# A change to a kernel

A Trainium2 kernel in Tile. Each change is traced through the code before it is run; then its result is given, and at the end why.

## The inputs

From the reference program:

~~~python
D_MODEL = 1024
BATCH = 1
SEQ = 1024
DEPTH = 1
DEC_BATCH = 8
DEC_SEQ = 4
PAST_LEN = 8192
PAGE_SIZE = 128
M_HEADS = 16
M_HEAD_DIM = 64
M_INNER = M_HEADS * M_HEAD_DIM
M_GROUPS = 4
M_STATE = 128
M_CONV = 4
M_CONV_DIM = M_INNER + 2 * M_GROUPS * M_STATE
M_CHUNK = 64
M_DT_MIN = 0.001
M_DT_MAX = 0.1
H_HEADS = 8
H_KEY = 128
H_VAL = 128
H_QK = H_HEADS * H_KEY
H_INNER = H_HEADS * H_VAL
H_CHUNK = 32
D_FF = 2816
ALPHA = (2.0 * DEPTH) ** 0.25
BETA = (8.0 * DEPTH) ** -0.25
EPS = 1e-5
F32 = jnp.float32
_IN_SIZES = (M_INNER, M_CONV_DIM, M_HEADS, H_QK, H_QK, H_INNER, H_INNER, D_MODEL, D_MODEL)
IN_COLS = sum(_IN_SIZES)
kernel_name = 'hybrid_ssd_hgrn2_macaron_deepnorm_step'
_first_inputs = setup_inputs
_narrow_inputs = setup_inputs
~~~

The reference program's inputs, by name, type and shape:

~~~text
x_prompt: float32 [1, 1024, 1024]
x_sample: float32 [8, 4, 1024]
state_conv: float32 [1, 8, 3, 2048]
state_ssm: float32 [1, 8, 16, 64, 128]
state_hgrn: float32 [1, 8, 8, 128, 128]
ffn1_w_gate: float32 [1, 1024, 2816]
ffn1_w_up: float32 [1, 1024, 2816]
ffn1_w_down: float32 [1, 2816, 1024]
ln1_g: float32 [1, 1024]
ln1_b: float32 [1, 1024]
w_in: float32 [1, 1024, 9232]
conv_w: float32 [1, 4, 2048]
conv_b: float32 [1, 2048]
dt_bias: float32 [1, 16]
a_log: float32 [1, 16]
d_skip: float32 [1, 16]
m_norm_w: float32 [1, 1024]
w_m_out: float32 [1, 1024, 1024]
hgrn_lb_param: float32 [2, 1024]
h_norm_w: float32 [1, 1024]
w_h_out: float32 [1, 1024, 1024]
w_o: float32 [1, 1024, 1024]
ln2_g: float32 [1, 1024]
ln2_b: float32 [1, 1024]
ffn2_w_gate: float32 [1, 1024, 2816]
ffn2_w_up: float32 [1, 1024, 2816]
ffn2_w_down: float32 [1, 2816, 1024]
ln3_g: float32 [1, 1024]
ln3_b: float32 [1, 1024]
~~~

## The kernel

This version passes the check below. Parts that the changes do not touch are left out, as marked.

~~~python
from collections import deque
from contextlib import ExitStack
import numpy as np
import concourse.bacc as bacc
import concourse.bass as bass
import concourse.tile as tile
from concourse import mybir
from concourse.bass_utils import run_bass_kernel_spmd
F32 = mybir.dt.float32
F32R = mybir.dt.float32r
U32 = mybir.dt.uint32
I32 = mybir.dt.int32
AF = mybir.ActivationFunctionType
ALU = mybir.AluOpType
P = 128
T = 1056
NT = 1024
CH = [(0, 384), (384, 384), (768, 288)]
# ... lines 19 to 24 stand in the diff
C_ID, C_TRI, C_ONE, C_MEAN, C_BD, C_SM, C_SB, C_SEL, C_SC, C_MK, C_END = 0, 128, 256, 384, 512, 640, 768, 896, 904, 1576, 1832
N_GATE_H, N_GATE_S = 4, 1
B_HGRN, B_SSD = 6.0, 7.7
def block_offset(b):
    c = 2 if b == 8 else b // 3
    return c, b * 128 - CH[c][0]
def shape_constants():
# ... lines 32 to 46 left out
    c[:, C_SC:C_SC + 672] = r
    m = np.arange(256)
    c[:, C_MK:C_END] = m % 32 // 4 == m // 32
    return c
def body(tc, I, O):
    nc = tc.nc
    V, A, G, PE = nc.vector, nc.scalar, nc.gpsimd, nc.tensor
# ... lines 54 to 68 stand in the diff
        ident = cst[:, C_ID:C_ID + P]
        tri = cst[:, C_TRI:C_TRI + P]
        ones = cst[:, C_ONE:C_ONE + P]
        omean = cst[:, C_MEAN:C_MEAN + P]
        one_col = cst[:, C_ONE:C_ONE + 1]
        mean_col = cst[:, C_MEAN:C_MEAN + 1]
        bd64 = cst[:, C_BD:C_BD + P]
        sm = cst[:, C_SM:C_SM + P]
        sb = cst[:, C_SB:C_SB + P]
        sel = cst[:, C_SEL:C_SEL + 8]
        identr = const.tile([P, P], F32R, name="identr")
        A.copy(identr, ident)
        vt = const.tile([P, 144], F32, name="vt")
        vh = const.tile([P, 144], F32, name="vh")
# ... lines 83 to 98 stand in the diff
            A.copy(dst_h, src)
            V.tensor_tensor(dst_l, src, dst_h.bitcast(F32), op=ALU.subtract)
        def load_half(srcs):
            w = raw_pool.tile([P, 544], F32, name="wraw", tag="wraw")
            n = 0
            for s, off, tot in srcs:
                if len(s.shape) == 2:
                    dma(w[:, 0:s.shape[1]], s)
                    n = s.shape[1]
                else:
                    k, f = s.shape[1], s.shape[2]
                    dma(w[:, 0:k * tot].rearrange("p (k f) -> p k f", f=tot)[:, :, off:off + f], s)
                    n = k * tot
            return w[:, 0:n]
        def split_half(w):
            n = w.shape[1]
            h = wgt_pool.tile([P, 544], F32R, name="wh", tag="wh")
            l = wgt_pool.tile([P, 544], F32R, name="wl", tag="wl")
            split(h[:, 0:n], l[:, 0:n], w)
            return h, l
        def load_cols(w, col):
            wr = w.rearrange("(k p) f -> p k f", p=P)
            return [load_half([(wr[:, 4 * i:4 * i + 4, col:col + P], 0, P)]) for i in range(2)]
        def split_cols(raws):
            hs = [split_half(r) for r in raws]
            return lambda k: tuple(t[:, (k % 4) * P:(k % 4 + 1) * P] for t in hs[k // 4])
        def col_unit(w, col):
            return split_cols(load_cols(w, col))
        def row_halves(w, t):
            return [split_half(load_half([(w[t * P:(t + 1) * P, 512 * i:512 * i + 512], 0, 512)])) for i in range(2)]
        def row_unit(w, t):
            hs = row_halves(w, t)
            return lambda m: tuple(x[:, (m % 4) * P:(m % 4 + 1) * P] for x in hs[m // 4])
        def acc3(ps, wgt, mov, first, last):
            PE.matmul(ps, lhsT=wgt[0], rhs=mov[0], start=first, stop=False)
            PE.matmul(ps, lhsT=wgt[0], rhs=mov[1], start=False, stop=False)
            PE.matmul(ps, lhsT=wgt[1], rhs=mov[0], start=False, stop=last)
# ... lines 136 to 142 stand in the diff
            for i, (off, n) in enumerate(spans(c)):
                for k, src in enumerate(srcs):
                    PE.matmul(ps[:n, i:i + 1], lhsT=src[:, off:off + n], rhs=col, start=k == 0, stop=k == len(srcs) - 1)
        def small(n):
            return tiny.tile([P, 4], F32, name=n, tag="tiny")
        def affine_sums(ps, c, a, b):
            v = small("v")
            if c == 2:
                G.memset(v, 1.0)
# ... lines 152 to 156 left out
        def rsqrt(v):
# ... lines 158 to 160 left out
            for _ in range(3):
                V.tensor_tensor(t, y, y, op=ALU.mult)
                V.scalar_tensor_tensor(t, t, -0.5, v, op0=ALU.mult, op1=ALU.mult)
                V.scalar_tensor_tensor(y, t, 1.5, y, op0=ALU.add, op1=ALU.mult)
            return y
        def spread(ps, y, c):
            for i, (off, n) in enumerate(spans(c)):
                transpose(ps[:, off:off + n], y[:n, i:i + 1].to_broadcast([n, P]), ident[:n, :n])
        queue = deque()
        def tick(cost):
            if queue:
                queue[0][0] -= cost
            while queue and queue[0][0] <= 0:
                queue.popleft()[1]()
        def flush():
            while queue:
                queue.popleft()[1]()
        def add_feature(lp, sums, c, m):
            w = CH[c][1]
            if m == 0:
                sums[c] = lp.tile([P, 384], F32, name="tot", tag="tot", bufs=3)[:, 0:w]
            elif m == 1:
                G.tensor_tensor(sums[c], RES[c][:, 0, :], RES[c][:, 1, :], op=ALU.add)
            else:
                G.tensor_tensor(sums[c], sums[c], RES[c][:, m, :], op=ALU.add)
        def layer_norm(c, lp, tot, g, b, eps, residual, costs):
            w = CH[c][1]
            r = RES[c]
            st = {}
            def center():
                ps = bank(both=True)
                PE.matmul(ps[:, 0:w], lhsT=omean, rhs=tot, start=True, stop=True)
                odd = lp.tile([P, 384], F32, name="odd", tag="tot", bufs=3)[:, 0:w]
                for k in range(8):
                    V.tensor_tensor(r[:, k, :], r[:, k, :], ps[:, 0:w], op=ALU.subtract)
                    d = (tot, odd)[k % 2]
                    q = d if k < 2 else lp.tile([P, 384], F32, name="sq", tag="sq", bufs=3)[:, 0:w]
                    A.activation(q, r[:, k, :], AF.Square)
                    if k >= 2:
                        (V, G)[k % 2].tensor_tensor(d, d, q, op=ALU.add)
                st["sq"] = [tot, odd]
            def stats():
                ps = bank(both=True)
                token_sums(ps, st["sq"], mean_col, c)
                st["r"] = rsqrt(affine_sums(ps, c, 1.0, eps))
            def output():
                ps = bank(both=True)
                spread(ps, st["r"], c)
# ... lines 209 to 304 stand in the diff
            place[key + (c,)] = n_long[0] % 22
            t = pre[key + (c,)] = dst()
            if key[0] == "q":
                A.copy(t[:, 0:w], ps)
            elif key[0] == "f":
                A.activation(t[:, 0:w], ps, AF.Tanh, scale=-0.5)
            else:
                a = scratch()[:, 0:w]
                A.activation(a, ps, AF.Tanh, scale=0.5)
                V.scalar_tensor_tensor(t[:, 0:w], a, 1.0, ps, op0=ALU.add, op1=ALU.mult)
        n_long = [0]
# ... lines 316 to 341 stand in the diff
                    dma(rows[o:o + nr, 0:P], I[nm])
                dma(rows[0:64, P:2 * P], I["conv_w"])
                ps = bank(both=True)
                transpose(ps[:, 0:80], rows[0:80, 0:P], ident[:80, :80])
# ... lines 346 to 354 stand in the diff
                    flush()
                if key not in units:
# ... lines 357 to 363 stand in the diff
        ymd = dram.tile([P, 8, T], F32, name="ymd")
        gates = [dram.tile([P, 8, T], F32, name=f"gate{i}") for i in range(2)]
        win = I["w_in"].rearrange("(k p) f -> p k f", p=P)
        long_pool = pool("long", 1, stack=early)
        with ExitStack() as st:
            wp = pool("mixw", 1, side="right", stack=st)
            cp = pool("mixc", 1, side="right", stack=st)
            def slot(n):
                return wp.tile([P, 384], F32, name=n, tag="w", bufs=16)
# ... lines 373 to 377 left out
            jobs, done, later = deque(), set(), []
# ... lines 379 to 388 left out
            def run_part():
                prepare(0)
                load(1)
                tag, _, _, parts, _, unit = jobs[0]
                cost, fn = parts.popleft()
# ... lines 394 to 403 left out
            def after(n, fn):
                later.append((state["tick"] + n, fn))
# ... lines 406 to 420 left out
            def proj_part(c, fn):
                def part(unit):
                    ps = bank()[:, 0:CH[c][1]]
                    project(ps, unit, c)
                    fn(c, ps)
# ... lines 426 to 428 left out
            def add_gate(i, m):
                def fn(c, ps):
                    o, w = CH[c]
                    s = slot("gate")[:, 0:w]
                    A.activation(s, ps, AF.Tanh, scale=0.5)
                    dma(gates[i][:, m, o:o + w], s)
# ... lines 435 to 456 left out
            def conv_part(ft):
                def fn(c, ps):
                    U = cp.tile([P, 388], F32, name="U", tag="U", bufs=2)
# ... lines 460 to 466 left out
                    else:
                        A.copy(U[:, 3:259], ps[:, 0:256])
                        us = U[:, 259:315].rearrange("p (b t) -> p b t", t=7)
# ... lines 470 to 475 left out
                    acc = slot("cacc")
# ... lines 477 to 484 left out
                    th = slot("th")
# ... lines 486 to 497 left out
            with ExitStack() as st2:
# ... lines 499 to 524 left out
                def add_v(j):
                    n = 272 if j == 0 else 256
                    def load_v():
                        hs = []
                        for i in range(4):
                            ks = slice(2 * i, 2 * i + 2)
                            s = [(win[:, ks, V0 + 256 * j:V0 + 256 * j + 256], 0, n)]
                            if j == 0:
                                s.append((win[:, ks, DT0:DT0 + 16], 256, n))
                            hs.append(load_half(s))
                        return hs
                    def part(b):
                        def fn(hs):
                            c, off = block_offset(b)
                            m = 32 if b == 8 else P
                            if b % 3 == 0:
                                vtile[j, c] = hp.tile([P, 3, 256], F32, name="v", tag="v", bufs=5)
# ... lines 542 to 548 stand in the diff
                                A.copy(v3[0:32], ps[0:32, 0:256])
                                A.copy(v3[64:96], ps[0:32, 0:256])
                                V.tensor_tensor(v3[32:64], ps[0:32, 0:256], v3[0:32].bitcast(F32), op=ALU.subtract)
                            if j == 0:
                                V.tensor_copy(dtr[:m, b, :], ps[:m, 256:272])
                        return 2.6, fn
                    add_job(("v", j), load_v, lambda rs: [split_half(r) for r in rs], [part(b) for b in range(9)])
                def add_head(h):
                    for key, base in (("f", F0), ("q", Q0), ("og", OG0)):
# ... lines 558 to 560 left out
                lft, hst, S = {}, {}, {}
# ... lines 562 to 571 left out
                def chunk_start(h, c):
# ... lines 573 to 585 left out
                    d3 = ex[:, 18:18 + nb]
# ... lines 587 to 613 left out
                def chunk_operands(h, c, m6, d6, cc):
# ... lines 615 to 617 left out
                    kd, qd, qe, ke, kq, d3, dsm = hst[h, c]
# ... lines 619 to 633 left out
                def head_block(h, b):
                    c, off = block_offset(b)
# ... lines 636 to 641 left out
                    kd, qd, qe, ke, kq, d3, dsm = hst[h, c]
                    o, ss = hst[h, c, "o"], hst[h, c, "ss"]
                    hs = slice((h % 2) * P, (h % 2 + 1) * P)
                    n = 32 if b == 8 else P
                    bs = slice(off, off + n)
# ... lines 647 to 651 left out
                    def prompt_block():
                        p1 = bank(True)
# ... lines 654 to 704 left out
                        def update(kt, b0, m, s0):
                            vx = wp.tile([P, 384], F32R, name="vx", tag="w", bufs=16)[0:96, 0:m * P].rearrange("p (b v) -> p b v", v=P)
                            G.tensor_tensor(vx, vstack[h // 2][:, hs].bitcast(F32).unsqueeze(1).to_broadcast([96, m, P]),
                                            sel[0:96, b0:b0 + m].unsqueeze(2).to_broadcast([96, m, P]), op=ALU.mult)
                            def third():
                                p5 = bank(True)
                                PE.matmul(p5[:, 0:m * P], lhsT=kt, rhs=vx.rearrange("p b v -> p (b v)"), start=True, stop=True)
                                for i in range(m):
                                    V.scalar_tensor_tensor(s0[:, i, :], s0[:, i, :], dsm[:, b0 + i:b0 + i + 1],
                                                           p5[:, i * P:(i + 1) * P], op0=ALU.mult, op1=ALU.add)
                                dma(O["new_hgrn_sample"][b0:b0 + m, h].rearrange("b k v -> k b v"), s0)
                            after(1, third)
# ... lines 717 to 731 left out
                            V.scalar_tensor_tensor(y, ps[:, 0:w], vh[:, HNW + h:HNW + h + 1], pre["og", h, c][:, 0:w],
                                                   op0=ALU.mult, op1=ALU.mult)
# ... lines 734 to 828 left out
            with ExitStack() as st2:
# ... lines 830 to 849 left out
                def group_block(g, b):
# ... lines 851 to 887 left out
                    def second():
# ... lines 889 to 896 left out
                        for j in range(2):
                            for s in range(2):
                                hh = 2 * j + s
# ... lines 900 to 933 left out
                    def sample(b0, n, j, shared):
# ... lines 935 to 943 left out
                        def first():
# ... lines 945 to 950 left out
                        def second():
# ... lines 952 to 957 left out
                            tmp = block([3, 4], "ytmp")[:, 0:n, :]
# ... lines 959 to 972 left out
                    def norm():
                        sq = slot("sq")[:, 0:w]
                        s2 = slot("s2")[:, 0:w]
# ... lines 976 to 1003 left out
                def conv_out(q):
# ... lines 1005 to 1007 left out
                    for i in range(2):
                        nv = slot("nv")
                        A.copy(nv[0:27, 0:256], ps[0:27, 256 * i:256 * i + 256])
                        cs = slice(512 * q + 256 * i, 512 * q + 256 * i + 256)
# ... lines 1012 to 1020 left out
                for g in range(4):
# ... lines 1022 to 1025 left out
                    for b in range(9):
# ... lines 1027 to 1030 left out
                        if b < 8:
                            extra.append(lambda: decay_start(g, b + 1))
                        elif g < 3:
                            extra.append(lambda: decay_start(g + 1, 0))
                        stage(B_SSD, extra)
                for _ in range(10):
                    stage(B_SSD)
                while jobs:
# ... lines 1039 to 1048 stand in the diff
                def op_slot():
                    while True:
                        t = op.tile([P, 384], F32R, name="op", tag="op")
                        n_op[0] += 1
                        if n_op[0] - 1 not in late:
                            return t
                def operand(src, w, half=False):
# ... lines 1056 to 1063 left out
                def branch(c, i, yd, wname):
# ... lines 1065 to 1067 left out
                        t = yin_pool.tile([P, 384], F32, name="yin", tag="yin")[:, 0:w]
                        dma(t, yd[:, k, o:o + w])
                        mov.append(operand(t, w))
                    for m in range(8):
# ... lines 1072 to 1074 left out
                        ps = bank(both=True)[:, 0:w]
                        for k in range(8):
                            acc3(ps, u(k), mov[k], k == 0, k == 7)
                        r = RES[c][:, m, :]
                        if i == 1:
                            V.scalar_tensor_tensor(r, g, 1.0, ps, op0=ALU.add, op1=ALU.mult)
                        else:
                            V.scalar_tensor_tensor(g, g, 1.0, ps, op0=ALU.add, op1=ALU.mult)
# ... lines 1083 to 1093 stand in the diff
                        for k in range(8):
                            acc3(ps, u(k), mov[k], k == 0, k == 7)
# ... lines 1096 to 1109 stand in the diff
            dma(gb[:, 1, :], I["ln3_b"].partition_broadcast(P))
            def finish(c, terms):
                for b in BLKS[c]:
                    n, off = 32 if b == 8 else 128, block_offset(b)[1]
                    cols = slice(CH[c][0] + off, CH[c][0] + off + n)
                    y = fp.tile([P, 1024], F32, name="yout", tag="yout", bufs=3)
                    stt = tiny.tile([P, 16], F32, name="stt", tag="stt", bufs=3)
# ... lines 1117 to 1133 left out
                    for q in range(2):
                        qs = slice(512 * q, 512 * q + 512)
                        if b == 8 and q == 0:
                            V.scalar_tensor_tensor(y[:n, qs], pss[q][:n, :], stt[:n, 12:13], gb[:n, 0, qs], op0=ALU.subtract, op1=ALU.mult)
                            V.scalar_tensor_tensor(y[:n, qs], y[:n, qs], rstd, gb[:n, 1, qs], op0=ALU.mult, op1=ALU.add)
                        else:
                            A.activation(y[:n, qs], pss[q][:n, :], AF.Identity, scale=rstd, bias=stt[:n, 14:15])
                            V.tensor_tensor(y[:n, qs], y[:n, qs], gb[:n, 0, qs], op=ALU.mult)
                            (V if b == 8 else G).tensor_tensor(y[:n, qs], y[:n, qs], gb[:n, 1, qs], op=ALU.add)
                        if b == 8:
# ... lines 1144 to 1150 stand in the diff
    "new_conv_prompt": ((3, 2048), (1, 1, 3, 2048)),
    "new_ssm_prompt": ((16, 64, 128), (1, 1, 16, 64, 128)),
    "new_hgrn_prompt": ((8, 128, 128), (1, 1, 8, 128, 128)),
    "new_conv_sample": ((24, 2048), (1, 8, 3, 2048)),
# ... lines 1155 to 1170 left out
def kernel(**inputs):
    nc = bacc.Bacc("TRN2", target_bir_lowering=False, num_devices=1)
    arrays = host_arrays(inputs)
    I = {k: nc.dram_tensor(f"in_{k}", v.shape, mybir.dt.from_np(v.dtype), kind="ExternalInput").ap()
# ... lines 1175 to 1180 left out
~~~

## The check

Each version is built for the chip and then run in the instruction-level simulator with its race detector on. The run must end, and the outputs must be finite and agree with the reference within bounds. A version can fail by a data race, a semaphore race, a deadlock, NaN or inf, wrong values, a read of memory that it has not written, or a refusal by the build. The simulator fills memory that was never written with NaN and refuses most reads of bytes that still belong to an earlier tile. Tile gives a tile its slot at its first write; tiles of one tag take their slots in the order in which the code first writes them, while other ready work may be reordered; a deadlock over slots is found when the kernel is built.

## Change 1, to the kernel above

~~~diff
--- before.py
+++ after.py
@@ -19,6 +19,11 @@
 BLKS = [[0, 1, 2], [3, 4, 5], [6, 7, 8]]
 SG = [(0, 3), (3, 3), (6, 2)]
 DFF_T = 22
+NI = 264
+FIRST = (1, 2, 6, 5, 7, 3, 4)
+STEADY = (1, 6, 2, 5, 7, 3, 4)
+COMBO = {1: "11", 2: "21", 3: "22", 4: "t4", 5: "t1", 6: "t2", 7: "t3"}
+AHEAD = 4
 ALPHA = 2.0 ** 0.25
 EPS = 1e-5
 Z0, X0, DT0, Q0, F0, V0, OG0, GM0, GH0 = 0, 1024, 3072, 3088, 4112, 5136, 6160, 7184, 8208
@@ -54,15 +59,20 @@
     dma = nc.sync.dma_start
     with ExitStack() as ctx:
         def pool(name, bufs=1, stack=ctx, **k):
-            return stack.enter_context(tc.tile_pool(name=name, bufs=bufs, **k))
+            return stack.enter_context(tc.tile_pool(name=name, bufs=bufs, reuse_waits="tile", **k))
         const = pool("const")
         tiny = pool("tiny", 12)
-        act_pool = pool("act")
+        act_pool = pool("act", 16)
         raw_pool = pool("raw", 6)
         wgt_pool = pool("wgt", 6)
-        yin_pool = pool("yin", 2)
-        dense = pool("dense", 3, space=bass.MemoryType.PSUM)
-        mixps = pool("mixps", 5, space=bass.MemoryType.PSUM)
+        banks = {}
+        bank_stack = [ExitStack()]
+        def open_banks(up):
+            bank_stack[0].close()
+            bank_stack[0] = ctx.enter_context(ExitStack())
+            banks.clear()
+            for n, bufs in (("su", 3), ("aux", 2)) if up else (("dense", 3), ("mixps", 5)):
+                banks[n] = pool(n, bufs, stack=bank_stack[0], space=bass.MemoryType.PSUM)
         dram = pool("dram", space=bass.MemoryType.DRAM)
         cst = const.tile([P, C_SC], F32, name="cst")
         dma(cst[:, 0:P], I["consts"][:, 0:P])
@@ -83,16 +93,22 @@
         RES = []
         def residual_tiles(rp):
             RES[:] = [rp.tile([P, 8, w], F32, name=f"res{c}") for c, (_, w) in enumerate(CH)]
-        XH = [act_pool.tile([P, 8, w], F32R, name=f"xh{c}") for c, (_, w) in enumerate(CH)]
-        XL = [act_pool.tile([P, 8, w], F32R, name=f"xl{c}") for c, (_, w) in enumerate(CH)]
+        def wide(name, dt=F32R):
+            return act_pool.tile([P, T], dt, name=name, tag="a")
+        XH, XL = [], []
+        def xcols(c, k):
+            o, w = CH[c]
+            return XH[k][:, o:o + w], XL[k][:, o:o + w]
         flip = [0]
         def bank(mixer=False, both=False):
+            if "aux" in banks:
+                return banks["aux"].tile([P, 512], F32, name="px", tag="px")
             if both:
                 flip[0] += 1
                 mixer = flip[0] % 8 > 2
             if mixer:
-                return mixps.tile([P, 512], F32, name="pm", tag="pm")
-            return dense.tile([P, 512], F32, name="pd", tag="pd")
+                return banks["mixps"].tile([P, 512], F32, name="pm", tag="pm")
+            return banks["dense"].tile([P, 512], F32, name="pd", tag="pd")
         def transpose(out, src, unit):
             PE.transpose(out, src, unit)
         def split(dst_h, dst_l, src):
@@ -136,7 +152,7 @@
         def project(ps, unit, c):
             w = CH[c][1]
             for k in range(8):
-                acc3(ps[:, 0:w], unit(k), (XH[c][:, k, :], XL[c][:, k, :]), k == 0, k == 7)
+                acc3(ps[:, 0:w], unit(k), xcols(c, k), k == 0, k == 7)
         def spans(c):
             return [(0, P), (P, P), (2 * P, CH[c][1] - 2 * P)]
         def token_sums(ps, srcs, col, c):
@@ -209,96 +225,206 @@
                 for k in range(8):
                     rk, gk, bk = r[:, k, :], vt[:, g + k:g + k + 1], vt[:, b + k:b + k + 1]
                     V.scalar_tensor_tensor(rk, rk, gk, ps[:, 0:w], op0=ALU.mult, op1=ALU.mult)
-                    hi, lo = XH[c][:, k, :], XL[c][:, k, :]
+                    if residual is not None:
+                        A.activation(rk, rk, AF.Identity, bias=bk)
+                        if k % 4 == 3:
+                            o = CH[c][0]
+                            dma(residual[:, k - 3:k + 1, o:o + w], r[:, k - 3:k + 1, :])
+                        continue
+                    hi, lo = xcols(c, k)
                     if k % 4 == 0:
                         A.activation(hi, rk, AF.Identity, bias=bk)
                         V.scalar_tensor_tensor(lo, rk, bk, hi.bitcast(F32), op0=ALU.add, op1=ALU.subtract)
-                        if residual:
-                            G.tensor_scalar(rk, rk, bk, None, op0=ALU.add)
                     else:
                         A.activation(rk, rk, AF.Identity, bias=bk)
                         A.copy(hi, rk)
                         G.tensor_tensor(lo, rk, hi.bitcast(F32), op=ALU.subtract)
             for cost, fn in zip(costs, (center, stats, output)):
                 queue.append([cost, fn])
-        N_LAST = 2
+        TAIL = 4
         HEAD0 = [("f", 0), ("q", 0), ("f", 1), ("q", 1), ("og", 0), ("og", 1), ("f", 2), ("q", 2), ("og", 2)]
         LN1_COST = [(3, 9, 6), (3, 9, 6), (3, 9, 6)]
         LN2_COST = [(3, 6, 6), (5, 10, 6), (1, 7, 3)]
-        def ffn(fp, wg, wu, wd, after, each=None, before=None, then=None, finish=None):
-            hid = {}
-            def up(t, cs=(0, 1, 2), before=None):
-                if before:
-                    wr = wg.rearrange("(k p) f -> p k f", p=P)
-                    hs = []
-                    for q in range(2):
-                        before(0, [q])
-                        hs.append(split_half(load_half([(wr[:, 4 * q:4 * q + 4, 0:P], 0, P)])))
-                    dma(cst[:, P:C_SC], I["consts"][:, P:C_SC])
-                    ug = lambda k: tuple(x[:, (k % 4) * P:(k % 4 + 1) * P] for x in hs[k // 4])
+        hidd = dram.tile([P, DFF_T, T], F32, name="hidd")
+        xd = [dram.tile([P, 8, T], F32, name=f"xd{i}") for i in range(2)]
+        def combo_tiles(alloc):
+            return {COMBO[m]: (alloc(f"ch{m}"), alloc(f"cl{m}")) for m in STEADY}
+        def act_combos():
+            x = combo_tiles(lambda n: act_pool.tile([P, 4, NI], F32R, name=n, tag="a"))
+            pair = [act_pool.tile([P, 2, 2, NI], F32, name=f"blk{i}", tag="a") for i in range(2)]
+            return x, pair
+        def build_combos(x, src, tmp, r):
+            ks = slice(2 * r, 2 * r + 2)
+            b11, b12, b21, b22 = src
+            d1, d3, d2, d4 = tmp
+            def half(n, v):
+                def go():
+                    hi, lo = x[n]
+                    split(hi[:, ks, :], lo[:, ks, :], v)
+                return go
+            def diff(eng, d, a, b):
+                return lambda: eng.tensor_tensor(d, a, b, op=ALU.subtract)
+            return [half("11", b11), half("21", b21), diff(V, d1, b12, b11), diff(G, d3, b22, b12), half("22", b22),
+                    diff(V, d2, b22, d1), half("t2", d2), half("t1", d1), half("t3", d3), diff(V, d4, b21, d2), half("t4", d4)]
+        def reload_combos(x, pair, store, i):
+            def loads(r):
+                def go():
+                    for kp in range(2):
+                        for s in range(2):
+                            o = (2 * i + s) * NI
+                            dma(pair[kp][:, s], store[:, 4 * kp + 2 * r:4 * kp + 2 * r + 2, o:o + NI])
+                return go
+            src = [pair[0][:, 0], pair[0][:, 1], pair[1][:, 0], pair[1][:, 1]]
+            out = []
+            for r in range(2):
+                out += [loads(r)] + build_combos(x, src, src, r)
+            return out
+        def up_phase(evp, wg, wu, XC, steps, between):
+            prods = [(s, m) for s, st in enumerate(steps) for m in (FIRST if s == 0 else STEADY)]
+            W = [dict() for _ in steps]
+            views = [w.rearrange("(k p) f -> p k f", p=P) for w in (wg, wu)]
+            sil, acc = {}, {}
+            def quarter(s, kp, ph):
+                if (kp, ph) not in W[s]:
+                    kind, t, _ = steps[s]
+                    col = (t + ph) * P
+                    W[s][kp, ph] = load_half([(views[kind][:, 4 * kp:4 * kp + 4, col:col + P], 0, P)])
+                return W[s][kp, ph]
+            def add(s, n, a, b, op):
+                t = W[s][n] = evp.tile([P, 512], F32, name="ws", tag="ws", bufs=4)
+                G.tensor_tensor(t, a, b, op=op)
+            def sums(s, m):
+                if m == 6:
+                    add(s, "s1", quarter(s, 0, 1), quarter(s, 1, 1), ALU.add)
+                    add(s, "s2", W[s]["s1"], quarter(s, 0, 0), ALU.subtract)
+                elif m == 7:
+                    add(s, "s3", quarter(s, 0, 0), quarter(s, 0, 1), ALU.subtract)
+                elif m == 3:
+                    add(s, "s4", quarter(s, 1, 0), W[s]["s2"], ALU.subtract)
+            def loads(s, m):
+                for q in {1: [(0, 0)], 6: [(0, 1), (1, 1)], 2: [(1, 0)]}.get(m, []):
+                    quarter(s, *q)
+            def halves(s, m):
+                src = {1: (0, 0), 2: (1, 0), 3: "s4", 4: (1, 1), 5: "s1", 6: "s2", 7: "s3"}[m]
+                W[s]["w", m] = split_half(W[s][src])
+            at = [0, 0, 0]
+            def advance(n):
+                for i, (fn, d) in enumerate(((loads, AHEAD + 6), (sums, AHEAD + 2), (halves, AHEAD))):
+                    while at[i] < min(n + d, len(prods)):
+                        fn(*prods[at[i]])
+                        at[i] += 1
+            def part(n):
+                return evp.tile([P, 2, NI], F32, name=n, tag="part", bufs=4)
+            def result(s, ph, tau, base, ps, ins):
+                kind, t, _ = steps[s]
+                ni = len(ins)
+                if kind == 0:
+                    g = sil[t, ph, tau, ins[0]] = evp.tile([P, 2, NI], F32, name="sil", tag="sil", bufs=5)
+                    g = g[:, 0:ni]
+                    if base is None:
+                        A.activation(g, ps, AF.Silu)
+                    else:
+                        V.tensor_tensor(g, base, ps, op=ALU.add)
+                        A.activation(g, g, AF.Silu)
                 else:
-                    ug = col_unit(wg, t * P)
-                uu = col_unit(wu, t * P)
-                if t not in hid:
-                    hid[t] = tuple(fp.tile([P, T], F32R, name=n, tag=n, bufs=3) for n in ("hh", "hl"))
-                hh, hl = hid[t]
+                    h = evp.tile([P, 2, NI], F32, name="hid", tag="hid", bufs=4)[:, 0:ni]
+                    g = sil.pop((t, ph, tau, ins[0]))[:, 0:ni]
+                    if base is None:
+                        V.tensor_tensor(h, ps, g, op=ALU.mult)
+                    else:
+                        V.tensor_tensor(h, base, ps, op=ALU.add)
+                        V.tensor_tensor(h, h, g, op=ALU.mult)
+                    o = hidd[:, t + ph, :].rearrange("p (i s c) -> p i s c", i=2, s=2)
+                    dma(o[:, ins[0]:ins[0] + ni, tau, :], h)
+            for n, (s, m) in enumerate(prods):
+                advance(n)
+                ins = steps[s][2]
+                ni = len(ins)
+                if m in (1, 6, 5, 7):
+                    acc[m] = banks["su"].tile([P, 2, 512], F32, name="ps", tag="ps")
+                ps = acc[{2: 1, 3: 5, 4: 7}.get(m, m)]
+                wh, wl = W[s].pop(("w", m))
+                for j, i in enumerate(ins):
+                    xh, xl = XC[i][COMBO[m]]
+                    o = ps[:, j, 0:NI]
+                    for k in range(4):
+                        f = m in (1, 6, 5, 7) and k == 0
+                        ws = slice(k * P, (k + 1) * P)
+                        more = m in (2, 3, 4)
+                        for q, (w, x) in enumerate(((wh, xh), (wh, xl), (wl, xh))):
+                            PE.matmul(o, lhsT=w[:, ws], rhs=x[:, k, :], start=f and q == 0, stop=k == 3 and q == 2,
+                                      skip_group_check=more)
+                v = ps[:, 0:ni, 0:NI]
+                if m == 1:
+                    acc["s1"] = part("s1")[:, 0:ni]
+                    A.copy(acc["s1"], v)
+                elif m == 6:
+                    acc["p"] = part("pp")[:, 0:ni]
+                    V.tensor_tensor(acc["p"], acc["s1"], v, op=ALU.add)
+                elif m == 2:
+                    result(s, 0, 0, None, v, ins)
+                elif m == 5:
+                    acc["q"] = part("qq")[:, 0:ni]
+                    V.tensor_tensor(acc["q"], acc["p"], v, op=ALU.add)
+                elif m == 7:
+                    result(s, 1, 1, acc["q"], v, ins)
+                elif m == 3:
+                    result(s, 0, 1, acc["p"], v, ins)
+                else:
+                    result(s, 1, 0, acc["p"], v, ins)
+                between(n, ni)
+        STEPS = [(k, t, (i,)) for i, ts in ((0, (0, 2)), (1, (0, 2))) for t in ts for k in range(2)]
+        STEPS += [(k, t, (0, 1)) for t in range(4, DFF_T, 2) for k in range(2)]
+        def run_jobs(jobs, n):
+            for _ in range(min(n, len(jobs))):
+                jobs.popleft()()
+        hid = {}
+        def load_hid(hst, f, alloc):
+            hh, hl = hid[f] = alloc("hh"), alloc("hl")
+            for i in range(2):
+                h = slice(528 * i, 528 * i + 528)
+                t = hst.tile([P, 528], F32, name="hst", tag="hst", bufs=3)
+                dma(t, hidd[:, f, h])
+                split(hh[:, h], hl[:, h], t)
+        def load_res(store):
+            for k in range(8):
+                for c, (o, w) in enumerate(CH):
+                    dma(RES[c][:, k, :], store[:, k, o:o + w])
+        def down_half(ts, us, half, cs, each=None):
+            for m in range(4 * half, 4 * half + 4):
                 for c in cs:
-                    if before and c:
-                        before(c)
-                    if c == 2 and t == 0:
-                        flush()
-                    o, w = CH[c]
-                    pg, pu = bank(both=True), bank(both=True)
-                    project(pg, ug, c)
-                    s = fp.tile([P, 384], F32, name="sil", tag="sil")[:, 0:w]
-                    A.activation(s, pg[:, 0:w], AF.Silu)
-                    tick(w * 0.0102)
-                    project(pu, uu, c)
-                    V.tensor_tensor(s, pu[:, 0:w], s, op=ALU.mult)
-                    split(hh[:, o:o + w], hl[:, o:o + w], s)
-                    tick(w * 0.0102)
-            def down(ts, cs=None):
-                us = [row_unit(wd, t) for t in ts]
-                def part(m, c):
                     o, w = CH[c]
                     ps = bank(both=True)[:, 0:w]
                     for i, t in enumerate(ts):
                         hh, hl = hid[t]
-                        acc3(ps, us[i](m), (hh[:, o:o + w], hl[:, o:o + w]), i == 0, i == len(ts) - 1)
+                        u = tuple(x[:, (m % 4) * P:(m % 4 + 1) * P] for x in us[i])
+                        acc3(ps, u, (hh[:, o:o + w], hl[:, o:o + w]), i == 0, i == len(ts) - 1)
                     r = RES[c][:, m, :]
                     if ts[0] == 0:
                         V.scalar_tensor_tensor(r, r, 2 * ALPHA, ps, op0=ALU.mult, op1=ALU.add)
                     else:
                         V.tensor_tensor(r, r, ps, op=ALU.add)
+                    if each:
+                        each(c, m)
                     tick(len(ts) * w * 0.00128)
-                for m in range(8):
-                    for c in cs or range(3):
-                        part(m, c)
-                        if cs and each:
-                            each(c, m)
-            n = DFF_T - N_LAST
-            up(0, before=before)
-            up(1)
-            if then:
-                then()
-            for t in range(0, n, 2):
-                if t + 2 < n:
-                    up(t + 2)
-                down((t, t + 1))
-                if t + 3 < n:
-                    up(t + 3)
-            for c in range(3):
-                for t in range(n, DFF_T):
-                    up(t, [c])
-                ts = tuple(range(n, DFF_T))
-                if finish:
-                    finish(c, [hid[t] + (row_halves(wd, t),) for t in ts])
-                else:
-                    down(ts, [c])
-                    after(c)
+        def row_half(w, t, i):
+            return split_half(load_half([(w[t * P:(t + 1) * P, 512 * i:512 * i + 512], 0, 512)]))
+        def down_start(hst, wd):
+            for f in range(3):
+                load_hid(hst, f, wide)
+            return [row_half(wd, f, 0) for f in range(3)]
+        def down_main(hst, wd, us):
+            for g in range(0, DFF_T - TAIL, 3):
+                ts = (g, g + 1, g + 2)
+                us2 = [row_half(wd, f, 1) for f in ts]
+                down_half(ts, us, 0, range(3))
+                if g + 3 < DFF_T - TAIL:
+                    for f in range(g + 3, g + 6):
+                        load_hid(hst, f, wide)
+                    us = [row_half(wd, f, 0) for f in range(g + 3, g + 6)]
+                down_half(ts, us2, 1, range(3))
         LN1G, LN1B, LN2G, LN2B, CB, MNW, HNW, LB, CW = 0, 8, 16, 24, 32, 48, 56, 64, 80
         early = ctx.enter_context(ExitStack())
-        early_pool = pool("early", 1, stack=early)
         pre, place = {}, {}
         def keep(key, c, ps, dst, scratch):
             w = CH[c][1]
@@ -316,26 +442,36 @@
         def early_slot():
             n_long[0] += 1
             return early_pool.tile([P, 384], F32, name="e", tag="e", bufs=9)
+        open_banks(True)
+        xc0, pair = act_combos()
         with ExitStack() as st:
-            residual_tiles(pool("res1", side="right", stack=st))
-            fp = pool("ffn1", 4, side="right", stack=st)
-            lp = pool("ln1", 2, side="right", stack=st)
-            def load_x(c, qs=(0, 1)):
-                for b, q in [(b, q) for q in qs for b in BLKS[c]]:
-                    n = 128 if b < 8 else 32
-                    off = block_offset(b)[1]
-                    src = I["x_prompt"][b * P:(b + 1) * P, :] if b < 8 else I["x_sample"]
-                    xt = raw_pool.tile([P, 544], F32, name="xt", tag="wraw")
-                    dma(xt[:n, 0:512], src[:, 512 * q:512 * q + 512])
-                    ps = bank(both=True)
-                    for f in range(4):
-                        transpose(ps[:, f * n:(f + 1) * n], xt[:n, f * P:(f + 1) * P], ident[:n, :n])
-                    ks, ts = slice(4 * q, 4 * q + 4), slice(off, off + n)
-                    hi, lo = XH[c][:, ks, ts], XL[c][:, ks, ts]
-                    split(hi, lo, ps[:, 0:4 * n].rearrange("p (f t) -> p f t", f=4))
-                    G.tensor_tensor(RES[c][:, ks, ts], hi.bitcast(F32), lo.bitcast(F32), op=ALU.add)
+            evp = pool("ev1", 1, stack=st)
+            x32_stack = st.enter_context(ExitStack())
+            x32_pool = pool("x32", side="right", stack=x32_stack)
+            X32 = [x32_pool.tile([P, 8, 2 * NI], F32, name=f"x32{i}") for i in range(2)]
+            turn = [0]
+            def load_block(b, q):
+                n = 128 if b < 8 else 32
+                src = I["x_prompt"][b * P:(b + 1) * P, :] if b < 8 else I["x_sample"]
+                xt = raw_pool.tile([P, 544], F32, name="xt", tag="wraw")
+                dma(xt[:n, 0:512], src[:, 512 * q:512 * q + 512])
+                ps = bank()
+                for f in range(4):
+                    transpose(ps[:, f * n:(f + 1) * n], xt[:n, f * P:(f + 1) * P], ident[:n, :n])
+                pv = ps[:, 0:4 * n].rearrange("p (f t) -> p f t", f=4)
+                for i in range(2):
+                    lo, hi = max(b * P, 528 * i), min(b * P + n, 528 * i + 528)
+                    if lo < hi:
+                        turn[0] += 1
+                        d, s = X32[i][:, 4 * q:4 * q + 4, lo - 528 * i:hi - 528 * i], pv[:, :, lo - b * P:hi - b * P]
+                        if turn[0] % 2:
+                            A.copy(d, s)
+                        else:
+                            V.tensor_copy(d, s)
+            def store_x(i, q):
+                dma(xd[0][:, 4 * q:4 * q + 4, 528 * i:528 * i + 528], X32[i][:, 4 * q:4 * q + 4, :])
             def load_rows():
-                rows = fp.tile([P, 256], F32, name="rows", tag="sil")
+                rows = evp.tile([P, 256], F32, name="rows", tag="part", bufs=4)
                 for i, (nm, nr) in enumerate([("ln1_g", 8), ("ln1_b", 8), ("ln2_g", 8), ("ln2_b", 8), ("conv_b", 16),
                                               ("m_norm_w", 8), ("h_norm_w", 8), ("hgrn_lb_param", 16)]):
                     o = [0, 8, 16, 24, 32, 48, 56, 64][i]
@@ -346,9 +482,55 @@
                 transpose(ps[:, 80:144], rows[0:64, P:2 * P], ident[:64, :64])
                 A.copy(vt, ps[:, 0:144])
                 V.tensor_scalar(vh, vt, 0.5, None, op0=ALU.mult)
+            for bs in ((0, 1, 2), (3, 4)):
+                for q in range(2):
+                    for b in bs:
+                        load_block(b, q)
+            def block_views(i, r):
+                return [X32[i][:, 4 * kp + 2 * r:4 * kp + 2 * r + 2, s * NI:(s + 1) * NI] for kp in range(2) for s in range(2)]
+            tmp = [pair[0][:, 0], pair[0][:, 1], pair[1][:, 0], pair[1][:, 1]]
+            for a, b in zip(build_combos(xc0, block_views(0, 0), tmp, 0), build_combos(xc0, block_views(0, 1), tmp, 1)):
+                pass
+            first = [build_combos(xc0, block_views(0, r), tmp, r) for r in range(2)]
+            for fns in (first[0][0:2], first[1][0:2], first[0][2:], first[1][2:]):
+                for fn in fns:
+                    fn()
+            jobs = deque()
+            jobs.extend([lambda q=q: store_x(0, q) for q in range(2)])
+            jobs.append(lambda: dma(cst[:, P:C_SC], I["consts"][:, P:C_SC]))
+            for b in range(5, 9):
+                jobs.extend([lambda b=b, q=q: load_block(b, q) for q in range(2)])
+            jobs.extend([lambda q=q: store_x(1, q) for q in range(2)])
+            jobs.append(load_rows)
+            xc1 = {}
+            def open_second():
+                x32_stack.close()
+                p1 = pool("c1a", 1, side="right", stack=st)
+                xc1.update(combo_tiles(lambda n: p1.tile([P, 4, NI], F32R, name=n)))
+                jobs.extend(reload_combos(xc1, pair, xd[0], 1))
+            jobs.append(open_second)
+            up_phase(evp, I["ffn1_w_gate"], I["ffn1_w_up"], [xc0, xc1], STEPS, lambda n, ni: run_jobs(jobs, 2))
+        early_pool = pool("early", 1, stack=early)
+        open_banks(False)
+        with ExitStack() as st:
+            residual_tiles(pool("res1", side="right", stack=st))
+            hst = pool("hst1", side="right", stack=st)
+            wd = I["ffn1_w_down"]
+            us = down_start(hst, wd)
+            load_res(xd[0])
+            lp = pool("ln1", 2, side="right", stack=st)
+            tp = pool("tail1", 1, side="right", stack=st)
+            down_main(hst, wd, us)
+            tail = tuple(range(DFF_T - TAIL, DFF_T))
+            for f in tail:
+                load_hid(hst, f, lambda n: tp.tile([P, T], F32R, name=n, tag="th", bufs=2 * TAIL))
+            XH[:] = [wide(f"xh{k}") for k in range(8)]
+            XL[:] = [wide(f"xl{k}") for k in range(8)]
             sums = {}
-            ffn(fp, I["ffn1_w_gate"], I["ffn1_w_up"], I["ffn1_w_down"],
-                lambda c: layer_norm(c, lp, sums[c], LN1G, LN1B, 4 * EPS, False, LN1_COST[c]), lambda c, m: add_feature(lp, sums, c, m), load_x, load_rows)
+            for c in range(3):
+                for half in range(2):
+                    down_half(tail, [row_half(wd, f, half) for f in tail], half, [c], lambda c, m: add_feature(lp, sums, c, m))
+                layer_norm(c, lp, sums[c], LN1G, LN1B, 4 * EPS, None, LN1_COST[c])
             units = {}
             for key, c in HEAD0:
                 if c == 2:
@@ -357,7 +539,7 @@
                     units[key] = col_unit(I["w_in"], {"f": F0, "q": Q0, "og": OG0}[key])
                 ps = bank(both=True)[:, 0:CH[c][1]]
                 project(ps, units[key], c)
-                keep((key, 0), c, ps, early_slot, lambda: fp.tile([P, 384], F32, name="sil", tag="sil"))
+                keep((key, 0), c, ps, early_slot, lambda: lp.tile([P, 384], F32, name="sq", tag="sq", bufs=3))
                 tick(CH[c][1] * 0.0102)
         acumd = dram.tile([144, P], F32, name="acumd")
         yhd = dram.tile([P, 8, T], F32, name="yhd")
@@ -542,7 +724,7 @@
                             ps = bank()
                             for k in range(8):
                                 w = tuple(t[:, (k % 2) * n:(k % 2 + 1) * n] for t in hs[k // 2])
-                                acc3(ps[:m, 0:n], (XH[c][:, k, off:off + m], XL[c][:, k, off:off + m]), w, k == 0, k == 7)
+                                acc3(ps[:m, 0:n], (XH[k][:, b * P:b * P + m], XL[k][:, b * P:b * P + m]), w, k == 0, k == 7)
                             A.copy(vtile[j, c][:m, b % 3, :], ps[:m, 0:256])
                             if b == 8:
                                 v3 = vstack[j] = hp.tile([96, 256], F32R, name="v3", tag="v3", bufs=2)
@@ -1039,10 +1221,12 @@
                     run_part()
         early.close()
         with ExitStack() as st:
-            residual_tiles(pool("res2", side="right", stack=st))
-            lp = pool("ln2", 2, side="right", stack=st)
+            res2_stack = st.enter_context(ExitStack())
+            residual_tiles(pool("res2", side="right", stack=res2_stack))
+            lp = pool("ln2", 2, side="right", stack=res2_stack)
             with ExitStack() as st2:
                 op = pool("outp", 32, stack=st2)
+                yin_pool = pool("yin", 2, side="right", stack=st2)
                 gp = pool("gatep", 2, stack=st2)
                 late = {place["x", ft, 2] for ft in (6, 7, 11, 15)} | {place["z", ft, 2] for ft in (6, 7)}
                 n_op = [0]
@@ -1083,11 +1267,17 @@
                             G.tensor_tensor(r, r, g, op=ALU.add)
                         tick(w * 0.0102)
                 sums = {}
+                combos, jobs = [], deque()
                 def mix_out(c):
                     w = CH[c][1]
                     mov = [operand(RES[c][:, k, :], w, True) for k in range(8)]
                     for k in range(8):
-                        G.tensor_tensor(RES[c][:, k, :], XH[c][:, k, :].bitcast(F32), XL[c][:, k, :].bitcast(F32), op=ALU.add)
+                        xh, xl = xcols(c, k)
+                        G.tensor_tensor(RES[c][:, k, :], xh.bitcast(F32), xl.bitcast(F32), op=ALU.add)
+                    if c == 2:
+                        flush()
+                        combos.extend(act_combos())
+                        jobs.extend(reload_combos(combos[0], combos[1], xd[1], 0))
                     for m in range(8):
                         u = col_unit(I["w_o"], m * P)
                         ps = bank(both=True)[:, 0:w]
@@ -1096,14 +1286,39 @@
                         r = RES[c][:, m, :]
                         V.scalar_tensor_tensor(r, r, ALPHA, ps, op0=ALU.mult, op1=ALU.add)
                         add_feature(lp, sums, c, m)
+                        run_jobs(jobs, 3)
                         tick(w * 0.0102)
-                    layer_norm(c, lp, sums[c], LN2G, LN2B, EPS, True, LN2_COST[c])
+                    layer_norm(c, lp, sums[c], LN2G, LN2B, EPS, xd[1], LN2_COST[c])
                 for c in range(3):
                     branch(c, 1, yhd, "w_h_out")
                     if c:
                         mix_out(c - 1)
                     branch(c, 0, ymd, "w_m_out")
                 mix_out(2)
+                run_jobs(jobs, len(jobs))
+            xc0, pair = combos
+            open_banks(True)
+            ev_stack = st.enter_context(ExitStack())
+            evp = pool("ev2", 1, stack=ev_stack)
+            xc1, jobs, opened = {}, deque(), []
+            def between(n, ni):
+                tick(ni * 1.43)
+                if n == 13:
+                    flush()
+                    res2_stack.close()
+                    p1 = pool("c1b", 1, side="right", stack=ev_stack)
+                    xc1.update(combo_tiles(lambda n: p1.tile([P, 4, NI], F32R, name=n)))
+                    jobs.extend(reload_combos(xc1, pair, xd[1], 1))
+                run_jobs(jobs, 2)
+            up_phase(evp, I["ffn2_w_gate"], I["ffn2_w_up"], [xc0, xc1], STEPS, between)
+            ev_stack.close()
+            open_banks(False)
+            residual_tiles(pool("res3", side="right", stack=st))
+            hst = pool("hst2", side="right", stack=st)
+            wd = I["ffn2_w_down"]
+            us = down_start(hst, wd)
+            load_res(xd[1])
+            wt = pool("wt", 1, side="right", stack=st)
             fp = pool("ffn2", 4, stack=st)
             gb = fp.tile([P, 2, 1024], F32, name="gb", tag="gb", bufs=1)
             dma(gb[:, 0, :], I["ln3_g"].partition_broadcast(P))
@@ -1144,7 +1359,21 @@
                             dma(dst[:, qs], y[:n, qs])
                     if b != 8:
                         dma(dst, y[:n, :])
-            ffn(fp, I["ffn2_w_gate"], I["ffn2_w_up"], I["ffn2_w_down"], None, finish=finish)
+            down_main(hst, wd, us)
+            tail = range(DFF_T - TAIL, DFF_T)
+            for f in tail:
+                load_hid(hst, f, wide)
+            terms = []
+            for f in tail:
+                us = []
+                for q in range(2):
+                    h = wt.tile([P, 512], F32R, name="th", tag="th", bufs=2 * TAIL)
+                    l = wt.tile([P, 512], F32R, name="tl", tag="tl", bufs=2 * TAIL)
+                    split(h, l, load_half([(wd[f * P:(f + 1) * P, 512 * q:512 * q + 512], 0, 512)]))
+                    us.append((h, l))
+                terms.append(hid[f] + (us,))
+            for c in range(3):
+                finish(c, terms)
 _OUT = {
     "y_prompt": ((1024, 1024), (1, 1024, 1024)),
     "y_sample": ((32, 1024), (8, 4, 1024)),
~~~

### Trace

1. The hunks, in order.
 - Constants: `NI`, product orders `FIRST`/`STEADY`, `COMBO` and `AHEAD`.
 - Pools: `act` becomes 16 slots of tag "a"; `yin` moves; PSUM pools are opened by `open_banks` (su 3, aux 2, or dense 3, mixps 5).
 - `XH`/`XL`: eight [P, T] tiles each, read through `xcols`, or directly in `add_v`. `project` and `add_v` follow.
 - `layer_norm`: with `residual` given, the result goes to a DRAM store instead of `XH`/`XL`.
 - `ffn` is replaced by `build_combos`, `reload_combos`, `up_phase`, `load_hid`, `down_half`, `down_main`; new DRAM `hidd` and `xd`.
 - Phase 1: `X32`, `load_block`, jobs, `open_second`, then the down phase with tail.
 - Phase 2: `mix_out` starts the reload, `between` reloads the second half, then down and `finish`.

2. PSUM: is there room, and do the groups hold? `su` tiles are [P, 2, 512] fp32, two banks each, so 3 × 2 + 2 aux = 8 banks. The other layout is 3 + 5 = 8. `start=f and q == 0` fires once per bank, for m in (1, 6, 5, 7); each j has its own bank. Products 2, 3, 4 add onto 1, 5, 7 without start. By the Trainium skill's PSUM page the bits stay set until another start covers that bank, and a synchronised read in mid-group is allowed. Tile orders the read between. This closes.

3. Slots of `su`: tiles appear as 1, 6, 5, 7 per step. The fourth needs tile 1 or tile 6 back; tile 1 ends at m = 2 and tile 6 at its read into `pp`, both earlier in both orders. The next step's 1 takes the other of those two slots, free by then. The next 6 needs tile 5, freed at m = 3. Closed.

4. Slots of `wraw` (6): can the look-ahead lock? `advance(0)` loads positions 0 to 9: four quarters of step 0 and four of step 1, eight in all. The last two wait. Sums to position 5 come in the same `advance`; s1 to s4 fill the four `ws` slots and need only step 0's quarters. After s3, quarter (0,1) is free, and (0,0) once its split is done. In a middle trip, the load at q = 7(s+1)+1 is the seventh live quarter and is freed by s3 of step s, position q − 4, issued by that same `advance`. Nothing it needs lies behind the blocked DMA in a tag's order. No cycle.

5. `part` (4 slots): at most s1, pp, qq and, once, `rows`; s1 ends at pp. `sil` (5): four are made by the kind 0 step and all popped in the next step. `wh`/`wl` (6): split four ahead, freed by the products in order. Closed.

6. SBUF, bytes per partition. const 3616 + 512 + 576 + 576 = 5280; tiny about 576; act 16 × 4224 = 67584; raw 13056; wgt 26112: 112608.
 - Phase 1 up: evp 8192 + 8448 + 10560 + 8448 = 35648; with c1a 14 × 4224 = 59136 the total is 207392.
 - Phase 1 down: early 13824, res 33792, hst 6336, ln 9216, tail 33792: 209568.
 - The limit is about 208 KiB, about 212,800. It fits by about 3,200, on the printed tiles.

7. Does the seven-product algebra give the four blocks? Weights: A11 = quarter (0,0), A12 = (1,0), A21 = (0,1), A22 = (1,1). s1 = A21 + A22, s2 = s1 − A11, s3 = A11 − A21, s4 = A12 − s2. Inputs intended: t1 = b12 − b11, t3 = b22 − b12, t2 = b22 − t1, t4 = b21 − t2. Then `p` = M1 + M6 and `q` = p + M5. The results M1+M2, q+M7, p+M5+M3 and p+M7+M4 are the right C11, C22, C12 and C21, given that t4 is negated against the usual form and M4 is added. The scheme is right.

8. Who makes the inputs, first build? `tmp` is the `pair` views and `src` is the `X32` views, disjoint. d1, d3, d2, d4 each have their own buffer and every b is intact. Blocks 0 to 4 cover tokens 0 to 639, so `X32[0]` (528 columns) is full before `first` runs. The `zip` loop with `pass` only builds closures. Correct.

9. The reload build: `out += [loads(r)] + build_combos(x, src, src, r)`, so `src` and `tmp` are the same four views. Unpacking: `b11, b12, b21, b22 = src` and `d1, d3, d2, d4 = tmp`. So d1 is b11's bytes, d3 is b12's, d2 is b21's, d4 is b22's. In list order:
 - "11" and "21" are split.
 - d1 = b12 − b11 over b11: b11 is finished with.
 - d3 = b22 − b12 over b12: finished with.
 - "22" is split.
 - `diff(V, d2, b22, d1)` writes over b21.
 - "t2", "t1", "t3" are split, correctly.
 - `diff(V, d4, b21, d2)`: b21 and d2 are now the same view, pair[1][:, 0].

 Is b21 still needed there? Yes: it is the first operand of t4, and its earlier split only served "21". Both operands hold t2, so d4 = 0 and both halves of "t4" are zero. Tile orders these accesses, so nothing races; the value is simply lost.

10. Does a zero t4 reach an output? Product 4 adds zero, so `result(s, 1, 0, acc["p"], v, ins)` gives p + M7 without M4. In phase 1 this holds for i = 1: gate and up of every odd hidden tile, tokens 528 to 791. The lost term A22·(b21 − t2) is of full size. These values go to `hidd`, then the down projection, `RES`, and on to layer 1's outputs. In phase 2 both halves come from `reload_combos`, so tokens 0 to 263 and 528 to 791 are wrong again in `y_prompt`. All values stay finite.

11. Remaining places.
 - `open_second` is job 15, reached at n = 7; its 24 reload jobs end at n = 19, before the first i = 1 product at n = 28. In phase 2, n = 13 to 24.
 - `store_x` and the last `load_block` come before `x32_stack.close()`.
 - `mix_out(2)` flushes chunks 0 and 1 to `xd[1]`, covering tokens 0 to 767, before reloading half 0; half 1 follows the `flush` at n = 13.
 - `XH`/`XL` have their last readers before `act_combos` takes the slots.
 - `hidd` is written for all 22 tiles before the down phase.
 - Forecast: no build refusal, slot cycle or unwritten read shows in the printed lines; the closest of step 6's margins is SBUF in the phase 1 down part.

12. Forecast: no build refusal, slot cycle or unwritten read shows in the printed lines; the closest margin is SBUF in the phase 1 down part. The certain fault on every schedule is step 9: in-place temporaries overwrite b21 before t4 is formed, so one of seven products vanishes. The run should end with finite but wrong outputs.

Verdict before the run: it gives wrong values (chance of passing: 3 in 100).

### Result

The version read memory that it had not written, or went out of bounds.

~~~text
RuntimeError: Attempt to read data for sbuf tensor xh0_7885 (id: 1014) accessed memory that's potentially conflicting with
  - hl_6734 (line 97, 
~~~

## Trying a fix

The read of `xh0_7885` meets bytes still held by `hl_6734`; line 97 belongs to `hl`, and the message is cut there. `XH` now spans all chunks, so the slot is taken while columns 384 to 767 remain unwritten. Recount `queue`: chunk 2's eight ticks cost 4 × 288 × 0.00128 = 1.47 each. Three finish chunk 0, three run chunk 1's `center`, and two leave its `stats` at 6.05. The `f` and `q` projections of chunk 0 tick 3.92 each and finish `stats`. Then `("f", 1)` projects before chunk 1's `output`, because the flush waits for `c == 2`. The change shortened the ticks. The repair must order the writer first: flushing at any nonzero `c` does so without relying on costs. Separately, step 9's lost `b21` needs `d2` placed over `b22`, and `d4` over `b21`.

~~~diff
--- before.py
+++ after.py
@@ -257,5 +257,5 @@
             ks = slice(2 * r, 2 * r + 2)
             b11, b12, b21, b22 = src
-            d1, d3, d2, d4 = tmp
+            d1, d3, d4, d2 = tmp
             def half(n, v):
                 def go():
@@ -534,5 +534,5 @@
             units = {}
             for key, c in HEAD0:
-                if c == 2:
+                if c:
                     flush()
                 if key not in units:
~~~

Chunk 0's output already runs during chunk 2's down products; the new flush writes chunks 1 and 2 before either is projected. The three `tot` slots still free in order, because `stats` of chunk 1 precedes `odd` of chunk 2. No tile is added, so space is unchanged. With the swapped names `b22` is last read as `d2` replaces it, and `b21` survives until `d4`. The remaining risk is a second-phase fault that the early stop hid. Chance of passing: 77 in 100.

The patched version passed the check.

The check passes: `("f", 1)` no longer reads unwritten columns. No run tested `d1, d3, d4, d2 = tmp` alone, and the patched version was not run on a chip. The second hunk adds more order than needed: `flush()` before `("f", 1)` also issues chunk 2's `center`, `stats` and `output` ahead of chunk 1's projections, which do not read them. Draining only chunk 1's entries there, with the flush at `c == 2` kept, would do.

## Why change 1 failed

The rule comes from the code: a matmul issued before the write it depends on reads what its slot held, and Tile cannot make it wait for a write the code has not yet issued. Only credits separated chunk 1's `output` from `("f", 1)`. Before the change, the tail's `up` also ticked, so that output had about 3.8 left and the 3.92 of `("f", 0)` issued it. The try's sentence that the change shortened the ticks is wrong for the single tick: a `down` tick of chunk 2 grew from 2 × 288 × 0.00128 = 0.74 to 1.47, and it is the loss of the four `up` ticks of 2.94 that lowered the total.

The rule for the second fault is that a temporary may take an operand's bytes only at or after that operand's last use: b22's last use is d2, b21's is d4. A chip would be harmed by the first fault: the matmuls would use stale hidden values (not run).

The trace in hindsight. No step visited the `HEAD0` loop. Step 11 closed `XH`/`XL` by their last readers before `act_combos` and never asked who writes chunk 1 before `project(ps, units[key], c)`; step 12 then found no unwritten read. The printed tick costs were enough to show it.

Step 9's fault holds on the code, but it would show only in compared values, which the failing run never reached. The patched version does not have it, and its pass does not say what that hunk alone would have changed. Step 12 called it the certain fault; the run stopped at the other one.

To carry over. When a change alters the work that paces a queue of deferred writers, replay the credits by hand up to each reader of their output, and look for an explicit gate in front of that reader.
